# A change to a kernel

A Trainium2 kernel in Tile for eight cores. Each change is traced through the code before it is run; then its result is given, and at the end why.

## The inputs

From the reference program:

~~~python
D_MODEL = 1024
BATCH = 1
SEQ = 128
DEPTH = 2
DEC_BATCH = 1
DEC_SEQ = 256
PAST_LEN = 128
GRID_W = 64
N_HEADS = 8
N_KV_HEADS = 2
HEAD_DIM = 64
ATTN_W = N_HEADS * HEAD_DIM
KV_W = N_KV_HEADS * HEAD_DIM
POOL_WINDOWS = (2, 4, 8, 16)
POOL_GROUPS = len(POOL_WINDOWS)
POOL_GROUP_W = 128
POOL_W = POOL_GROUPS * POOL_GROUP_W
A_IN_W = ATTN_W + 2 * KV_W + POOL_W
MIX_W = ATTN_W + POOL_W
CONV_W = D_MODEL
CONV_K = 3
PEER_HEADS = 8
PEER_NKEYS = 128
PEER_EXPERTS = PEER_NKEYS * PEER_NKEYS
PEER_TOPK = 16
PEER_DK = 128
PEER_BLOCK = 128
Q_BLOCK = 128
ROPE_THETA = 10000.0
N_ATTN_LAYERS = (DEPTH + 1) // 2
N_CONV_LAYERS = DEPTH // 2
EPS = 1e-6
kernel_name = "hybrid_diffusion_attn_pool_conv_peer_step"
_drawn_inputs = setup_float32
def setup_float32(seed: int = 0) -> dict:
    key = jax.random.key(0)
    ks = jax.random.split(key, 24)
    def nrm(k, shape, s):
        return jax.random.normal(k, shape, jnp.float32) * s
    D = D_MODEL
    return {
        "x_prompt": nrm(ks[0], (BATCH, SEQ, D), 1.0),
        "x_sample": nrm(ks[1], (DEC_BATCH, DEC_SEQ, D), 1.0),
        "cache_k": nrm(ks[2], (DEC_BATCH, N_ATTN_LAYERS, PAST_LEN, N_KV_HEADS, HEAD_DIM), 1.0),
        "cache_v": nrm(ks[3], (DEC_BATCH, N_ATTN_LAYERS, PAST_LEN, N_KV_HEADS, HEAD_DIM), 1.0),
        "c": nrm(ks[4], (DEC_BATCH, D), 1.0),
        "c_ctx": nrm(ks[5], (D,), 1.0),
        "mod_w": nrm(ks[6], (DEPTH, D, 6 * D), 0.5 * D ** -0.5),
        "mod_b": nrm(ks[7], (DEPTH, 6 * D), 0.02),
        "norm1_g": 1.0 + nrm(ks[8], (DEPTH, D), 0.02),
        "norm2_g": 1.0 + nrm(ks[9], (DEPTH, D), 0.02),
        "a_in_w": nrm(ks[10], (N_ATTN_LAYERS, D, A_IN_W), D ** -0.5),
        "a_out_w": nrm(ks[11], (N_ATTN_LAYERS, MIX_W, D), MIX_W ** -0.5),
        "q_norm_g": 1.0 + nrm(ks[12], (N_ATTN_LAYERS, HEAD_DIM), 0.02),
        "k_norm_g": 1.0 + nrm(ks[13], (N_ATTN_LAYERS, HEAD_DIM), 0.02),
        "pool_w": nrm(ks[14], (N_ATTN_LAYERS, POOL_GROUPS, POOL_GROUP_W, POOL_GROUP_W), POOL_GROUP_W ** -0.5),
        "pool_scale": 0.5 + nrm(ks[15], (N_ATTN_LAYERS, POOL_W), 0.1),
        "c_in_w": nrm(ks[16], (N_CONV_LAYERS, D, 3 * CONV_W), D ** -0.5),
        "c_conv_w": nrm(ks[17], (N_CONV_LAYERS, CONV_K, CONV_W), CONV_K ** -0.5),
        "c_out_w": nrm(ks[18], (N_CONV_LAYERS, CONV_W, D), CONV_W ** -0.5),
        "peer_wq": nrm(ks[19], (DEPTH, D, PEER_HEADS * 2 * PEER_DK), D ** -0.5),
        "peer_subkeys": nrm(ks[20], (DEPTH, 2, PEER_NKEYS, PEER_DK), PEER_DK ** -0.5),
        "peer_u": nrm(ks[21], (DEPTH, PEER_EXPERTS, D), D ** -0.5),
        "peer_v": nrm(ks[22], (DEPTH, PEER_EXPERTS, D), 0.5),
        "final_g": 1.0 + nrm(ks[23], (D,), 0.02),
    }
def setup_float32(seed=0):
    import zlib
    import numpy as np
    out = dict(_drawn_inputs(seed))
    spreads = {}
    factors = {'cache_k': 3.857,
     'cache_v': 3.38,
     'norm1_g': 2.959,
     'norm2_g': 3.024,
     'q_norm_g': 8.0,
     'k_norm_g': 2.819,
     'final_g': 2.918}
    for name, (base, spread) in spreads.items():
        noise = np.random.default_rng([zlib.crc32(name.encode()), seed]).standard_normal(out[name].shape)
        drawn = base * np.exp(spread * noise) if base else spread * noise
        out[name] = __import__('jax').numpy.asarray(drawn.astype(out[name].dtype))
    for name, factor in factors.items():
        out[name] = (out[name] * factor).astype(out[name].dtype)
    return out
def setup_inputs():
    return {k: jnp.asarray(v).astype(jnp.bfloat16) for k, v in setup_float32(0).items()}
~~~

## The kernel

This version passes the check below. Parts that the changes do not touch are left out, as marked.

~~~python
import numpy as np
from concourse import mybir, bass
BF = mybir.dt.bfloat16
F32 = mybir.dt.float32
F16 = mybir.dt.float16
I32 = mybir.dt.int32
OP = mybir.AluOpType
AF = mybir.ActivationFunctionType
AX = mybir.AxisListType
SH = ("core_a", "core_b", "hbm")
GROUPS = [list(range(8))]
EPS = 1e-6
# ... lines 13 to 54 left out
    for g, win in enumerate((2, 4, 8, 16)):
# ... lines 56 to 63 left out
def _body(tc, ins, outs):
    nc = tc.nc
    V, S, P, T = nc.vector, nc.scalar, nc.gpsimd, nc.tensor
    pid = nc.partition_id()
    rope_c = nc.inline_tensor(_rope_tables(), "rope_tab")
    band_c = nc.inline_tensor(_bands(), "band_tab")
    NT = (16, 32)
    NA = (128, 256)
    A, B = 0, 1
# ... lines 73 to 81 left out
    def next_phase(outs_, n):
        if phase[0] is not None:
            phase[0].close()
        phase[0] = Phase(outs_, n) if n else None
# ... lines 86 to 89 left out
    def gate(dma, on):
        tc.add_manual_dep(dma.ins, on.ins.name,
                          mybir.DependencyInfo(mybir.DependencyClass.Sync, mybir.DependencyReason.DATA))
# ... lines 93 to 96 left out
                f()
    with tc.sbuf_pool(name="sb", bufs=1) as sb, \
            tc.sbuf_pool(name="wk", bufs=2) as wk, \
            tc.psum_pool(name="ps", bufs=1) as ps:
# ... lines 101 to 109 stand in the diff
        rows = {}
        def addrows(key, ap, n):
            nonlocal r0
            S.dma_start(out=vrow[r0:r0 + n, :], in_=ap)
# ... lines 114 to 121 left out
        ma = {l: sb.tile([128, 8, 12], F32, name=f"ma{l}") for l in range(2)}
        mixr, halls, hks = {}, {}, {}
        def rx_mix(l):
            for s in (B, A):
                mixr[s] = sb.tile([128, 8, NT[s]], F16, name=f"mixr{l}{s}", tag=f"mixr{s}")
            return [flat(mixr[s]) for s in (B, A)]
        def rx_hall(l, n):
            for s in (B, A):
                halls[l, n, s] = sb.tile([128, 8, 8, NT[s]], F16, name=f"hall{l}{n}{s}", tag=f"hall{n}{s}")
            return [flat(halls[l, n, s]) for s in (B, A)]
        def rx_hk(l, s):
            hks[s] = sb.tile([128, 3, NT[s]], F16, name=f"hk{l}{s}", tag=f"hk{s}")
            return [flat(hks[s])]
        next_phase([flat(ma[0])] + rx_mix(0) + rx_hall(0, 1) + rx_hk(0, B), 6)
        m0p = tc.sbuf_pool(name="m0", bufs=1)
        m0 = m0p.__enter__()
        xt = m0.tile([128, 3, 1024], BF, name="xt")
        addrows("mod_b", ins["mod_b"].rearrange("l (m p) -> (l m) p", p=128), 12)
        addrows("n1", ins["norm1_g"].rearrange("l (k p) -> (l k) p", p=128), 16)
        addrows("n2", ins["norm2_g"].rearrange("l (k p) -> (l k) p", p=128), 16)
        addrows("fg", ins["final_g"].rearrange("(k p) -> k p", p=128), 8)
        addrows("cw", ins["c_conv_w"][0], 3)
        def uvt(name):
            return sb.tile([128, 2048], BF, name=name, tag="uv", bufs=16)
        def load_modw(l):
            r = []
            for c in range(3):
                mw = uvt(f"modw{l}_{c}")[:].rearrange("p (k c) -> p k c", k=8)
                nc.sync.dma_start(out=mw, in_=ins["mod_w"][l].rearrange("(k p) c -> p k c", p=128)[
# ... lines 151 to 166 stand in the diff
                        channel_multiplier=1)
        identh = sb.tile([128, 128], F16, name="identh")
        V.tensor_copy(identh[:], ident[:])
        ones = sb.tile([128, 128], BF, name="ones")
        V.memset(ones[:], 1.0)
        nrange = sb.tile([128, 1], F32, name="nrange")
        V.memset(nrange[:], -VAL_RANGE / 2)
        def preload(func):
            S.activation(warm[:], one_a[:], func)
        cp_ = pt([128, 16], BF, "tr", "cp_")
        T.transpose(cp_[:], crow[:], ident[0:16, 0:16])
        cvec = sb.tile([128, 16], F32, name="cvec")
        V.tensor_copy(cvec[:], cp_[:])
        sg = sb.tile([128, 16], F32, name="sg")
        S.activation(sg[:], cvec[:], AF.Exp, scale=-1.0)
        V.tensor_scalar(sg[:], sg[:], 1.0, None, OP.add)
        V.reciprocal(sg[:], sg[:])
        sc = sb.tile([128, 8, 2], F16, name="sc")
        V.tensor_tensor(sc[:].rearrange("p k s -> p s k"), cvec[:].rearrange("p (s k) -> p s k", s=2),
                        sg[:].rearrange("p (s k) -> p s k", s=2), OP.mult)
        vp = pt([128, 128], BF, "tr", "vp")
        T.transpose(vp[:], vrow[:], ident[:])
        vec = sb.tile([128, 128], F32, name="vec")
# ... lines 190 to 192 left out
        V.tensor_scalar(vec[:, rows["n1"]:rows["fg"] + 8], vec[:, rows["n1"]:rows["fg"] + 8], 32.0, None, OP.mult)
        def rsq(out, in_, n):
            w = in_.shape[-1]
            v = wk.tile([128, w], F32, name="rsv", tag=f"rsv{w}")
            V.tensor_scalar(v[:], in_, n * EPS, None, OP.add)
# ... lines 198 to 213 stand in the diff
            for n, key in ((0, "n1"), (1, "n2")):
                i = V.scalar_tensor_tensor(sca[:, n], mv[:, 3 * n + 1], 1.0,
                                       vcol(key, 8 * l, 8 * l + 8).unsqueeze(2).to_broadcast([128, 8, 2]),
                                       OP.add, OP.mult)
            mods[l] = (mv, sca)
            return i
        def mvec(l, t, s):
            mv, sca = mods[l]
            src = sca[:, t // 3] if t % 3 == 1 else mv[:, t]
            return src[:, :, s:s + 1].to_broadcast([128, 8, NT[s]])
        preload(AF.Sqrt)
# ... lines 225 to 243 stand in the diff
        band = m0.tile([128, 640], F16, name="band")
        nc.sync.dma_start(out=band[:], in_=band_c[bass.ds(pid // 2, 1)].rearrange("a p f -> (a p) f"))
        poolw = m0.tile([128, 64], BF, name="poolw")
        nc.sync.dma_start(out=poolw[:], in_=ins["pool_w"][0, 0])
        pscb = m0.tile([128, 1], BF, name="pscb")
        nc.sync.dma_start(out=pscb[64:128, :], in_=ins["pool_scale"].rearrange("a p -> p a"))
# ... lines 250 to 285 stand in the diff
        iota = sb.tile([128, 256], I32, name="iota")
        P.iota(iota[:], pattern=[[0, 2], [1, 128]], base=0, channel_multiplier=0)
        hT = m0.tile([128, 8, 384], F16, name="hT")
        mod0_done = late["m0"]
        mv0, sca0 = mods[0]
        zps = {t: pt([128, 320], F32, "mm", f"zp{t}") for t in (1, 2, 0)}
        def hmod(eng, k, a, b, s):
            if eng == "S":
                S.activation(hT[:, k, a:b], hps[k][:, a:b], AF.Identity, scale=sca0[:, 0, k, s:s + 1],
                             bias=mv0[:, 0, k, s:s + 1])
            else:
                V.tensor_scalar(hT[:, k, a:b], hps[k][:, a:b], sca0[:, 0, k, s:s + 1], mv0[:, 0, k, s:s + 1], OP.mult,
                                OP.add)
        for ts in ((1, 2), (0,)):
            for k in range(8):
                hmod("SV"[k % 2], k, ts[0] * 128, ts[-1] * 128 + 128, int(ts[0] > 0))
# ... lines 302 to 307 stand in the diff
        ckh = m0.tile([128, 64], F16, name="ckh")
        V.tensor_copy(ckh[:], ckv[:, 0, :])
        V.tensor_copy(vh[:, 3, :], ckv[:, 1, :])
        pending = []
        def flush():
            while pending:
                pending.pop(0)()
        def u_units(l, engs):
            uts, uns = [], {}
            def load(c, on=None):
                un = sb.tile([128, 2, 1024], BF, name=f"un{l}_{c}", tag="un", bufs=3)
                d = nc.sync.dma_start(out=un[:], in_=ins["peer_u"][l, c * 256:c * 256 + 256].rearrange(
                    "(j p) d -> p j d", p=128))
                gate(d, on or last["i"])
                uns[c] = un
            def unit(c, j, eng):
                if j == 0:
                    uts.append(uvt(f"ut{l}_{c}")[:].rearrange("p (j k e) -> p j k e", j=2, k=8))
                un, ut = uns[c], uts[c]
                up = pt([128, 8, 128], BF, "tr", "up")
                for k in range(8):
                    T.transpose(up[:, k, :], un[:, j, k * 128:k * 128 + 128], ident[:])
                if eng == "V":
                    V.tensor_copy(ut[:, j], up[:])
                else:
                    S.copy(ut[:, j], up[:])
                if j == 1 and c + 3 < 8:
                    pending.append(lambda: load(c + 3))
            return [(lambda c=i // 2, j=i % 2, e=engs[i % len(engs)]: unit(c, j, e)) for i in range(16)], \
                (lambda j: uts[j // 2][:, j % 2]), load
# ... lines 338 to 344 left out
        def scorew_units(l, wq, sk, eng):
            skT = sb.tile([128, 2, 128], BF, name=f"skT{l}", tag="skT")
            wqT = uvt(f"wqT{l}")[:].rearrange("p (a k e) -> p a k e", a=2, k=8)
            ws = sb.tile([128, 8, 256], F16, name=f"ws{l}", tag="ws")
# ... lines 349 to 353 left out
            def skt():
                skp = pt([128, 2, 128], BF, "tr", "skp")
# ... lines 356 to 358 left out
            def wqt(a):
                wp = pt([128, 8, 128], BF, "tr", "wp")
# ... lines 361 to 363 left out
            def wsu(k):
                wsp = pt([128, 2, 2, 128], F32, "tr", "wsp")
# ... lines 366 to 368 left out
                copy(ws[:, k:k + 2, :], wsp[:].rearrange("p j a e -> p j (a e)"))
            return [skt, lambda: wqt(0), lambda: wqt(1)] + [(lambda k=k: wsu(k)) for k in range(0, 8, 2)], ws
        def load_v(l, c, vts, on):
            vt = uvt(f"vt{l}_{c}")[:].rearrange("p (j d) -> p j d", j=2)
            gate(nc.sync.dma_start(out=vt, in_=ins["peer_v"][l, c * 256:c * 256 + 256].rearrange(
                "(j p) d -> p j d", p=128)), on)
            vts += [vt[:, 0], vt[:, 1]]
        wq0, sk0 = scorew_load(0, mod0_done)
        sw0, ws0 = scorew_units(0, wq0, sk0, "S")
        uu0, uts0, uload = u_units(0, "S")
# ... lines 379 to 390 stand in the diff
            gate(nc.sync.dma_start(out=mw, in_=ins["mod_w"][1].rearrange("(k p) c -> p k c", p=128)[
                :, :, c * 256:c * 256 + 256]), last["i"])
            modw1.append(mw)
        cin = sb.tile([128, 8, 3, 128], BF, name="cin")
        def load_cin(j):
            gate(nc.sync.dma_start(out=cin[:, :, j, :], in_=ins["c_in_w"][0].rearrange("(k p) c -> p k c", p=128)[
                :, :, bass.ds(pid * 128 + j * 1024, 128)]), last["i"])
        load_cin(0)
        vts0, vts1 = [], []
        for_u0 = iter(uu0)
        def fill(it, n=1):
            for _ in range(n):
                f = next(it, None)
                if f:
                    f()
        sqs = m0.tile([128, 6, 64], F32, name="sqs")
        s7 = m0.tile([128, 6], F32, name="s7")
        r7 = m0.tile([128, 6], F32, name="r7")
        qk = m0.tile([128, 3, 2, 64], F32, name="qk")
        qh = m0.tile([128, 3, 2, 64], F16, name="qh")
        ph = m0.tile([128, 3, 128], F16, name="ph")
        t1 = m0.tile([128, 2, 2, 64], F32, name="t1")
        t2 = m0.tile([128, 2, 2, 64], F32, name="t2")
        for t in (1, 2, 0):
# ... lines 415 to 422 stand in the diff
        qn(1)
        qn(2)
        preload(AF.Exp)
# ... lines 426 to 432 stand in the diff
        o6 = t2[:].rearrange("p t a (s h f) -> p (t a s) h f", s=2, h=2)
        for h in range(2):
            V.tensor_tensor(o6[:, :, h], q6[:, :, 1 - h], g6[:, :, h], OP.mult)
        V.tensor_tensor(qh[:, 1:3], t1[:], t2[:], OP.add)
        qT = m0.tile([64, 384], F16, name="qT")
        kT = m0.tile([64, 512], F16, name="kT")
        qkb = pt([64, 640], F16, "sc", "qkb")
        T.transpose(qkb[:, 512:640], ckh[:], identh[:])
        for t in (1, 2):
            T.transpose(qkb[:, t * 128 - 128:t * 128], qh[:, t, 0, :], identh[:])
# ... lines 443 to 448 stand in the diff
        mx = m0.tile([128, 3], F32, name="mx")
        zs = m0.tile([128, 3], F32, name="zs")
        pr = m0.tile([128, 3, 384], F16, name="pr")
        pT = m0.tile([128, 896], F16, name="pT")
        sps = {}
        def scores(t):
            ks, n = (0, 128) if t == 0 else (128, 384)
            sps[t] = sp = pt([128, 512], F32, "mm", "sp")
            T.matmul(sp[:, 0:n], lhsT=qT[:, t * 128:t * 128 + 128], rhs=kT[:, ks:ks + n], start=True, stop=True)
        def soft(t):
            n = 128 if t == 0 else 384
            V.tensor_reduce(mx[:, t:t + 1], sps[t][:, 0:n], AX.X, OP.max, negate=True)
            S.activation(pr[:, t, 0:n], sps[t][:, 0:n], AF.Exp, bias=mx[:, t:t + 1], accum_out=zs[:, t:t + 1])
        def soft2(t):
            n = 128 if t == 0 else 384
            V.reciprocal(zs[:, t:t + 1], zs[:, t:t + 1])
            V.tensor_scalar(pr[:, t, 0:n], pr[:, t, 0:n], zs[:, t:t + 1], None, OP.mult)
        scores(1)
        scores(2)
        for a in range(2):
            T.transpose(qka[:, a * 128:a * 128 + 128], qh[:, 0, a, :], identh[:])
# ... lines 470 to 475 left out
        soft(0)
        soft2(2)
        dp = pt([128, 384], F32, "g", "dp")
        T.matmul(dp[:, 0:128], lhsT=ph[:, 0, :], rhs=band[:, 0:128], start=True, stop=True)
# ... lines 480 to 488 stand in the diff
                T.transpose(ptb[:, kt, (t - 1) * 128:t * 128], pr[:, t, kt * 128:kt * 128 + 128], identh[:])
        V.tensor_copy(pT[:, 128:512], ptb[:].rearrange("p a b -> p (a b)")[:, 0:384])
        S.copy(pT[:, 512:896], ptb[:].rearrange("p a b -> p (a b)")[:, 384:768])
        yp = pt([128, 384], F32, "g", "yp")
        T.matmul(yp[64:128, :], lhsT=poolw[:], rhs=dT[:], start=True, stop=True)
        mixs = {s: sb.tile([128, 8, NT[s]], F16, name=f"mixs{s}", tag=f"mixs{s}") for s in (B, A)}
        S.activation(mixs[B][64:128], yp[64:128, 128:384].rearrange("p (s t) -> p s t", s=8), AF.Copy,
                     scale=psc[64:128, :])
        soft2(0)
        opb = pt([128, 256], F32, "mm", "opb")
# ... lines 499 to 505 left out
        preload(AF.Sqrt)
        pta = pt([128, 128], F16, "sc", "pta")
        T.transpose(pta[:], pr[:, 0, 0:128], identh[:])
        V.tensor_copy(pT[:, 0:128], pta[:])
        opa = pt([128, 128], F32, "mm", "opa")
        T.matmul(opa[0:64, :], lhsT=vh[:, 0, :], rhs=pT[:, 0:128], start=True, stop=True)
        S.activation(mixs[A][64:128], yp[64:128, 0:128].rearrange("p (s t) -> p s t", s=8), AF.Copy,
                     scale=psc[64:128, :])
        V.tensor_copy(mixs[A][0:64], opa[0:64, :].rearrange("p (s t) -> p s t", s=8))
        mix_exch(A, mixs[A])
        xp_ = pt([128, 8, 48], BF, "sc", "xp_")
# ... lines 517 to 520 left out
        def xtile(s, name):
            return sb.tile([128, 8, NT[s]], F32, name=f"x{name}{s}", tag=f"x{s}", bufs=2)
        for s in (B, A):
            x[s] = xtile(s, "0")
            x0_done = V.tensor_copy(x[s][:], xp_[:, :, off[s]:off[s] + NT[s]])
        def ftile(s, name, dt=F32):
            return wk.tile([128, 8, NT[s]], dt, name=name, tag=f"{name}{s}", bufs=1)
        def gated_add(s, l, t, src, name):
            o = ftile(s, "go")
            V.tensor_tensor(o[:], src, mvec(l, t, s), OP.mult)
# ... lines 531 to 543 stand in the diff
            V.tensor_tensor(q[:], x[s][:], x[s][:], OP.mult)
            P.tensor_tensor(xa[:], x[s][:], gain_, OP.mult)
            return xa, q
        def rsq_newton(out, in_, n, w):
            v = wk.tile([128, w], F32, name="rnv", tag=f"rnv{w}", bufs=1)
            y = wk.tile([128, w], F32, name="rny", tag=f"rny{w}", bufs=1)
            a = wk.tile([128, w], F32, name="rna", tag=f"rna{w}", bufs=1)
            V.tensor_scalar(v[:], in_, n * EPS, None, OP.add)
            V.tensor_scalar(y[:].bitcast(I32), v[:].bitcast(I32), 1, None, OP.logical_shift_right)
            V.tensor_scalar(y[:].bitcast(I32), y[:].bitcast(I32), -1.0, float(0x5f3759df), OP.mult, OP.add)
            for i in range(3):
                V.scalar_tensor_tensor(a[:], y[:], -0.5, y[:], OP.mult, OP.mult)
                V.tensor_tensor(a[:], a[:], v[:], OP.mult)
# ... lines 557 to 563 stand in the diff
            if newton:
                rsq_newton(r[:], np_[:], 1024, n)
            else:
                rsq(r[:], np_[:], 1024)
            rb = r[:].unsqueeze(1).to_broadcast([128, 8, n])
            if shift is None:
                V.tensor_tensor(out, xa[:], rb, OP.mult)
            else:
                V.tensor_tensor(xa[:], xa[:], rb, OP.mult)
                return V.tensor_tensor(out, xa[:], shift, OP.add)
        hall = {}
        def norm_a_l(s, l, n):
            return norm_a(s, mvec(l, 3 * n + 1, s))
        def norm_gather(s, l, n, xa, q, newton=False):
            hs = ftile(s, "hs", F16)
            last["i"] = norm_b(s, xa, q, hs[:], mvec(l, 3 * n, s), newton)
            hall[s] = halls[l, n, s]
            exch(hall[s][:], hs[:], repeat="R p k t -> S p k R t")
        rt = {}
        def score_mm(s, ws):
            rt[s] = []
            for t in range(NA[s] // 128):
                sp = pt([128, 256], F32, "sc", "rsp")
                for k in range(8):
                    T.matmul(sp[:], lhsT=hall[s][:, k].rearrange("p r t -> p (r t)")[:, t * 128:t * 128 + 128],
                             rhs=ws[:, k, :], start=(k == 0), stop=(k == 7))
                rt[s].append(sp)
        def topk(s):
# ... lines 592 to 629 left out
        def decode(s):
            nt = NA[s] // 128
            K16 = rt[s]
            ki16 = K16[:].bitcast(I32)
            dec = wk.tile([128, 2, nt, 16], I32, name="dec", tag=f"dec{s}", bufs=1)
            qv = wk.tile([128, nt, 16], I32, name="qv", tag=f"qv{s}", bufs=1)
            V.tensor_scalar(qv[:], ki16, VAL_BITS, None, OP.logical_shift_right)
            e = wk.tile([128, nt, 16], F32, name="e", tag=f"e{s}", bufs=1)
            th = wk.tile([128, nt, 16], F32, name="th", tag=f"th{s}", bufs=1)
            S.activation(th[:], qv[:], AF.Tanh, scale=0.5 / VAL_ONE, bias=nrange[:])
            V.tensor_scalar(dec[:, 0], ki16, 7, 127, OP.logical_shift_right, OP.bitwise_and)
            V.tensor_scalar(dec[:, 1], ki16, 127, None, OP.bitwise_and)
            tt = wk.tile([128, nt, 3, 16], F16, name="tt", tag=f"tt{s}", bufs=1)
            V.tensor_copy(tt[:, :, 0:2, :].rearrange("p t j k -> p j t k"), dec[:])
            V.tensor_scalar(e[:], th[:], -1.0, 1.0, OP.mult, OP.add)
            V.reciprocal(e[:], e[:])
            V.scalar_tensor_tensor(e[:], th[:], 1.0, e[:], OP.add, OP.mult)
            z = wk.tile([128, nt], F32, name="z", tag=f"z{s}", bufs=1)
            V.tensor_reduce(z[:], e[:], AX.X, OP.add)
            V.reciprocal(z[:], z[:])
            V.tensor_tensor(tt[:, :, 2, :], e[:], z[:].unsqueeze(2).to_broadcast([128, nt, 16]), OP.mult)
            rt[s] = tt
        def hk_exch(s, l):
            nt = NA[s] // 128
            tp = pt([48, NA[s]], F16, "tr", "tp")
            for t in range(nt):
                T.transpose(tp[:, t * 128:t * 128 + 128], rt[s][:, t].rearrange("p j k -> p (j k)"), identh[:])
            ts = wk.tile([48, NA[s]], F16, name="ts", tag=f"ts{s}", bufs=1)
            V.tensor_copy(ts[:], tp[:])
            exch(hks[s][:], ts[:], rearrange="R (j k) (S t) -> S (R k) j t", sizes=dict(k=16))
        oab = {}
        def onehot(s, c):
            oa = pp.tile([128, 128, 16], F16, name="oa", tag="oa", bufs=2)
            ob = pp.tile([128, 128, 16], F16, name="ob", tag="ob", bufs=2)
            def bc(j):
                return hks[s][:, j, c * 16:c * 16 + 16].unsqueeze(1).to_broadcast([128, 128, 16])
            V.tensor_tensor(ob[:], ramp[:], bc(1), OP.is_equal)
            V.tensor_tensor(oa[:], ramp[:], bc(0), OP.is_equal)
            V.tensor_tensor(oa[:], oa[:], bc(2), OP.mult)
            oab[s, c] = (oa, ob)
        gsds = {}
        def gate_mm(s, c, n4):
# ... lines 672 to 675 left out
            gp = pt([128, 4, 128], F32, "g", "gp")
# ... lines 677 to 702 left out
        def wmul(s, c):
            sl = slice(c * 16, c * 16 + 16)
            for j in range(0, 16, 8):
                a = acts[s][:, j:j + 8, :, sl].rearrange("p j r n -> p r j n")
                V.tensor_tensor(a, a, grs[s, c][:, :, j:j + 8, :], OP.mult)
        yrs = {}
        CD = (4, 2)
        def v_step(s, vts, l):
            cur = {}
            cd = CD[s]
            def step(d):
                c, i = d // cd, d % cd
                if i == 0:
                    cur["ys"] = sb.tile([128, 8, cd, NT[s]], F16, name=f"ys{s}", tag=f"ys{s}", bufs=2)
                ys = cur["ys"]
                vp = pt([128, NA[s]], F32, "mm", "vpp")
# ... lines 719 to 722 left out
                flush()
# ... lines 724 to 727 left out
        def ysum_mm(s, cs):
            if cs[0] == 0:
                yrs[s, "p"] = pt([128, 8, NT[s]], F32, "sc", f"ysum{s}")
            ysum = yrs[s, "p"]
            cd = CD[s]
            for c in cs:
                for r in range(8):
                    T.matmul(ysum[:, cd * c:cd * c + cd, :], lhsT=identh[:], rhs=yrs[s][c][:, r], start=(r == 0),
                             stop=(r == 7))
        def ysum_x(s, l):
# ... lines 738 to 764 stand in the diff
        vo = m0.tile([128, 2, 64], BF, name="vo")
        ko = m0.tile([128, 2, 64], BF, name="ko")
# ... lines 767 to 780 stand in the diff
        ppp = tc.sbuf_pool(name="pp", bufs=1, reuse_waits="tile")
        pp = ppp.__enter__()
        wo1 = sb.tile([128, 8, 1024], BF, name="wo1", tag="wo")
        def load_wo1(q):
            gate(nc.sync.dma_start(out=wo1[:, 2 * q:2 * q + 2, :], in_=ins["c_out_w"][0].rearrange(
                "(r p) d -> p r d", p=128)[:, 2 * q:2 * q + 2, :]), last["i"])
        def gq(s, c, a, b):
            def f():
                for n4 in range(a, b):
                    gate_mm(s, c, n4)
                if b == 4:
                    gate_ex(s, c)
            return f
        def join(*ds):
            r = {}
            for d in ds:
# ... lines 797 to 799 left out
        def gphase(l):
            if l == 0:
                return rx_gr(0) + rx_hk(0, A) + rx_y(0, B) + [flat(ma[1])], 9
            fas.update({s: sb.tile([NT[s], 8, 1024], BF, name=f"fa{s}", tag="wo") for s in (B,)})
            return rx_gr(1) + rx_hk(1, A) + rx_y(1, B) + rx_y(1, A) + [flat(fas[B])], 11
# ... lines 805 to 830 stand in the diff
        def load_wq1b():
            load_wq1()
            sw, late["ws1"] = scorew_units(1, *late["wq"], "V")
            late["sw"] += sw
        def sw1():
            late["sw"].pop(0)()
        run(8, v_step(B, vts0, 0), join(a_gates(), {
            0: [lambda: load_modw1(2), load_wq1b],
# ... lines 839 to 841 left out
            4: [lambda: load_wo1(1), lambda: modulation(1, modw1), sw1],
            5: [lambda: load_wo1(2), sw1, lambda: fill(for_u1)],
            6: [lambda: load_wo1(3), sw1, lambda: fill(for_u1), lambda: modulation_b(1)],
            7: [sw1, lambda: fill(for_u1, 2), lambda: uload1(2)],
        }))
        next_phase(rx_y(0, A) + rx_hall(1, 0) + rx_mix(1) + rx_hall(1, 1) + rx_hk(1, B), 9)
        run(8, v_step(A, vts0, 0), {
            0: [lambda: ysum_mm(B, (0, 1, 2)), sw1, sw1],
            1: [lambda: ysum_mm(B, (3,)), lambda: ysum_x(B, 0), lambda: nq.update({B: norm_a_l(B, 1, 0)})],
            3: [lambda: norm_gather(B, 1, 0, *nq[B])],
        })
        cps = {}
        def conv_mm(s):
            cps[s] = []
            for j in (1, 2, 0):
                cp = pt([128, NA[s]], F32, "mm", f"cp{j}")
# ... lines 858 to 860 left out
                cps[s].append(cp)
        def conv_rest(s):
            n = NA[s]
            gcs = pp.tile([128, n], F32, name="gcs", tag=f"gcs{s}")
            S.copy(gcs[:], cps[s][0][:])
            ups = pp.tile([128, n + 2], F32, name="ups", tag=f"ups{s}")
            V.memset(ups[:], 0.0)
            V.tensor_tensor(ups[:, 1:n + 1], gcs[:], cps[s][1][:], OP.mult)
            cy = pp.tile([128, n], F32, name="cy", tag=f"cy{s}")
            V.tensor_scalar(cy[:], ups[:, 0:n], vcol("cw", 0, 1), None, OP.mult)
            V.scalar_tensor_tensor(cy[:], ups[:, 1:n + 1], vcol("cw", 1, 2), cy[:], OP.mult, OP.add)
            V.scalar_tensor_tensor(cy[:], ups[:, 2:n + 2], vcol("cw", 2, 3), cy[:], OP.mult, OP.add)
            mixc = sb.tile([128, 8, NT[s]], F16, name=f"mixc{s}", tag=f"mixs{s}")
            V.tensor_tensor(mixc[:], cps[s][2][:].rearrange("p (r t) -> p r t", r=8),
                            cy[:].rearrange("p (r t) -> p r t", r=8), OP.mult)
            mix_exch(s, mixc)
        conv_mm(B)
        conv_rest(B)
        ysum_mm(A, (0, 1))
        ysum_x(A, 0)
# ... lines 881 to 901 stand in the diff
            nq[s] = norm_a(s, vcol("fg", 0, 8).unsqueeze(2).to_broadcast([128, 8, NT[s]]))
        def final_b(s):
            fn = ftile(s, "fn", BF)
            norm_b(s, *nq[s], fn[:], None)
            n = NT[s]
            fp = pt([n, 1024], BF, "tr", "fp")
            for k in range(8):
                T.transpose(fp[:, k * 128:k * 128 + 128], fn[:, k, :], ident[:])
            fs = sb.tile([n, 1024], BF, name=f"fs{s}", tag="un", bufs=3)
            V.tensor_copy(fs[:], fp[:])
            if s == A:
                fas[A] = sb.tile([n, 8, 1024], BF, name="faA", tag="wo")
                next_phase([flat(fas[A])], 1)
# ... lines 915 to 917 left out
        run(8, v_step(A, vts1, 1), {
# ... lines 919 to 922 left out
        ysum_mm(A, (0, 1))
        ysum_x(A, 1)
        final_a(A)
        final_b(A)
        next_phase([], 0)
        ppp.__exit__(None, None, None)
~~~

## The check

Each version is built for the chip and then run in the instruction-level simulator with its race detector on. The run must end, and the outputs must be finite and agree with the reference within bounds. A version can fail by a data race, a semaphore race, a deadlock, NaN or inf, wrong values, a read of memory that it has not written, or a refusal by the build. The simulator fills memory that was never written with NaN and refuses most reads of bytes that still belong to an earlier tile. Tile gives a tile its slot at its first write; tiles of one tag take their slots in the order in which the code first writes them, while other ready work may be reordered; a deadlock over slots is found when the kernel is built.

## Change 1, to the kernel above

~~~diff
--- before.py
+++ after.py
@@ -101,9 +101,13 @@
         banks = {"mm": 3, "tr": 2, "sc": 2, "g": 1}
         def pt(shape, dt, tag, name):
             return ps.tile(shape, dt, tag=tag, name=name, bufs=banks[tag])
+        one_a = sb.tile([128, 1], F32, name="one_a")
+        V.memset(one_a[:], 0.0)
+        warm = sb.tile([128, 1], F32, name="warm")
         crow = sb.tile([16, 128], BF, name="crow")
         nc.sync.dma_start(out=crow[0:8, :], in_=ins["c_ctx"].rearrange("(k p) -> k p", p=128))
         S.dma_start(out=crow[8:16, :], in_=ins["c"][0].rearrange("(k p) -> k p", p=128))
+        S.activation(warm[:], one_a[:], AF.Exp)
         vrow = sb.tile([128, 128], BF, name="vrow")
         V.memset(vrow[:], 0.0)
         r0 = 0
@@ -151,16 +155,13 @@
                     :, :, c * 256:c * 256 + 256])
                 r.append(mw)
             return r
+        for t in (1, 2):
+            nc.sync.dma_start(out=xt[:, t, :], in_=ins["x_sample"][0, t * 128 - 128:t * 128, :])
+        nc.sync.dma_start(out=xt[:, 0, :], in_=ins["x_prompt"][0])
         modw0 = load_modw(0)
-        nc.sync.dma_start(out=xt[:, 1:3, :], in_=ins["x_sample"][0].rearrange("(t p) d -> p t d", p=128))
-        nc.sync.dma_start(out=xt[:, 0, :], in_=ins["x_prompt"][0])
         grow = m0.tile([1, 128], BF, name="grow")
         S.dma_start(out=grow[:, 0:64], in_=ins["q_norm_g"][:, :])
         S.dma_start(out=grow[:, 64:128], in_=ins["k_norm_g"][:, :])
-        one_a = sb.tile([128, 1], F32, name="one_a")
-        V.memset(one_a[:], 0.0)
-        warm = sb.tile([128, 1], F32, name="warm")
-        S.activation(warm[:], one_a[:], AF.Exp)
         ident = sb.tile([128, 128], BF, name="ident")
         V.memset(ident[:], 0.0)
         P.affine_select(ident[:], ident[:], pattern=[[-1, 128]], compare_op=OP.not_equal, fill=1.0, base=0,
@@ -198,16 +199,20 @@
             S.activation(v[:], v[:], AF.Sqrt)
             V.reciprocal(out, v[:])
         mods, late = {}, {}
-        def modulation(l, modw):
-            mp = pt([128, 6, 2], F32, "sc", f"mp{l}")
-            for m in range(6):
+        def modulation_mm(l, modw, mp, ms):
+            for m in ms:
                 for k in range(8):
                     T.matmul(mp[:, m, :], lhsT=modw[m // 2][:, k, (m % 2) * 128:(m % 2) * 128 + 128], rhs=sc[:, k, :],
                              start=(k == 0), stop=(k == 7))
+        def modulation_x(l, mp):
             mine = sb.tile([128, 6, 2], F32, name=f"mine{l}")
             late["mine"] = V.tensor_tensor(mine[:], mp[:],
                             vcol("mod_b", 6 * l, 6 * l + 6).unsqueeze(2).to_broadcast([128, 6, 2]), OP.add)
             exch(ma[l][:], mine[:].rearrange("p m s -> p (m s)"), repeat="R p f -> S p R f")
+        def modulation(l, modw):
+            mp = pt([128, 6, 2], F32, "sc", f"mp{l}")
+            modulation_mm(l, modw, mp, range(6))
+            modulation_x(l, mp)
         def modulation_b(l):
             mv = ma[l][:].rearrange("p r (m s) -> p (r m) s", s=2).rearrange("p (t k) s -> p t k s", k=8)
             sca = sb.tile([128, 2, 8, 2], F32, name=f"sca{l}")
@@ -225,19 +230,34 @@
         ss = m0.tile([128, 3], F32, name="ss")
         rst = m0.tile([128, 3], F32, name="rst")
         xs = xt[:].bitcast(F16)
-        modulation(0, modw0)
-        rope = m0.tile([128, 2, 2, 64], F32, name="rope")
-        nc.sync.dma_start(out=rope[:], in_=rope_c[:])
         win = m0.tile([128, 8, 320], BF, name="win")
         wino = m0.tile([128, 8, 128], BF, name="wino")
         aw = ins["a_in_w"][0].rearrange("(k p) c -> p k c", p=128)
         kv = pid // 4
-        for o, cols in ((0, bass.ds(pid * 64, 64)), (64, bass.ds(kv * 64 + 512, 64)),
-                        (128, bass.ds(kv * 64 + 640, 64))):
-            gate(nc.sync.dma_start(out=win[:, :, o:o + 64], in_=aw[:, :, cols]), late["mine"])
+        for o, cols in ((0, bass.ds(pid * 64, 64)), (64, bass.ds(kv * 64 + 512, 64))):
+            nc.sync.dma_start(out=win[:, :, o:o + 64], in_=aw[:, :, cols])
+        wz = pt([128, 128], F32, "mm", "wz")
+        for _ in range(16):
+            T.matmul(wz[:], lhsT=ones[:], rhs=ones[:], start=True, stop=True)
+        hps = []
+        for k in range(8):
+            if k % 2 == 0:
+                hp = pt([128, 2, 384], F16, ("tr", "tr", "sc", "g")[k // 2], f"hp{k}")
+            hps.append(hp[:, k % 2, :])
+        mp0 = pt([128, 6, 2], F32, "sc", "mp0")
+        for i, t in enumerate((1, 2, 0)):
+            junk = m0.tile([128, 1024], BF, name="junk", tag="junk", bufs=2)
+            S.activation(junk[:], xt[:, t, :], AF.Square, accum_out=ss[:, t:t + 1])
+            rsq(rst[:, t:t + 1], ss[:, t:t + 1], 1024)
+            V.tensor_scalar(xs[:, t, :], xt[:, t, :], rst[:, t:t + 1], None, OP.mult)
+            for k in range(8):
+                T.transpose(hps[k][:, t * 128:t * 128 + 128], xs[:, t, k * 128:k * 128 + 128], identh[:])
+            modulation_mm(0, modw0, mp0, (2 * i, 2 * i + 1))
+        modulation_x(0, mp0)
+        gate(nc.sync.dma_start(out=win[:, :, 128:192], in_=aw[:, :, bass.ds(kv * 64 + 640, 64)]), late["mine"])
         nc.sync.dma_start(out=win[:, :, 192:320], in_=aw[:, :, bass.ds(pid // 2 * 128 + 768, 128)])
-        for o, cols in ((0, bass.ds(576 - kv * 64, 64)), (64, bass.ds(704 - kv * 64, 64))):
-            nc.sync.dma_start(out=wino[:, :, o:o + 64], in_=aw[:, :, cols])
+        rope = m0.tile([128, 2, 2, 64], F32, name="rope")
+        nc.sync.dma_start(out=rope[:], in_=rope_c[:])
         ckv = m0.tile([128, 2, 64], BF, name="ckv")
         nc.sync.dma_start(out=ckv[:, 0, :], in_=ins["cache_k"][0, 0, :, 0, :])
         nc.sync.dma_start(out=ckv[:, 1, :], in_=ins["cache_v"][0, 0, :, 0, :])
@@ -250,36 +270,23 @@
         xo = m0.tile([48, 1024], BF, name="xo")
         nc.sync.dma_start(out=xo[0:16, :], in_=ins["x_prompt"][0, bass.ds(pid * 16, 16), :])
         nc.sync.dma_start(out=xo[16:48, :], in_=ins["x_sample"][0, bass.ds(pid * 32, 32), :])
+        late["m0"] = modulation_b(0)
         gp = pt([128, 128], F32, "sc", "gp")
         T.matmul(gp[:], lhsT=ones[0:1, :], rhs=grow[:], start=True, stop=True)
         gain = m0.tile([128, 2, 64], F32, name="gain")
-        V.tensor_copy(gain[:, 0, :], gp[:, 0:64])
-        V.tensor_scalar(gain[:, 1, :], gp[:, 64:128], 8.0, None, OP.mult)
         gc = m0.tile([128, 2, 2, 64], F32, name="gc")
         gs = m0.tile([128, 2, 2, 64], F32, name="gs")
-        for t in range(2):
-            P.tensor_tensor(gc[:, t], gain[:], rope[:, t, 0:1, :].to_broadcast([128, 2, 64]), OP.mult)
-            for a in range(2):
-                g4 = gain[:, a].rearrange("p (s h f) -> p s h f", s=2, h=2)
-                o4 = gs[:, t, a].rearrange("p (s h f) -> p s h f", s=2, h=2)
-                r4 = rope[:, t, 1].rearrange("p (s h f) -> p s h f", s=2, h=2)
-                for h in range(2):
-                    P.tensor_tensor(o4[:, :, h], g4[:, :, 1 - h], r4[:, :, h], OP.mult)
-        for t in (1, 2, 0):
-            junk = m0.tile([128, 1024], BF, name="junk", tag="junk", bufs=2)
-            S.activation(junk[:], xt[:, t, :], AF.Square, accum_out=ss[:, t:t + 1])
-            rsq(rst[:, t:t + 1], ss[:, t:t + 1], 1024)
-            V.tensor_scalar(xs[:, t, :], xt[:, t, :], rst[:, t:t + 1], None, OP.mult)
-            if t == 1:
-                late["m0"] = modulation_b(0)
-        hps = []
-        for k in range(8):
-            if k % 2 == 0:
-                hp = pt([128, 2, 384], F16, ("tr", "tr", "sc", "g")[k // 2], f"hp{k}")
-            hps.append(hp[:, k % 2, :])
-        for t in (1, 2, 0):
-            for k in range(8):
-                T.transpose(hps[k][:, t * 128:t * 128 + 128], xs[:, t, k * 128:k * 128 + 128], identh[:])
+        def gains():
+            V.tensor_copy(gain[:, 0, :], gp[:, 0:64])
+            V.tensor_scalar(gain[:, 1, :], gp[:, 64:128], 8.0, None, OP.mult)
+            for t in range(2):
+                P.tensor_tensor(gc[:, t], gain[:], rope[:, t, 0:1, :].to_broadcast([128, 2, 64]), OP.mult)
+                for a in range(2):
+                    g4 = gain[:, a].rearrange("p (s h f) -> p s h f", s=2, h=2)
+                    o4 = gs[:, t, a].rearrange("p (s h f) -> p s h f", s=2, h=2)
+                    r4 = rope[:, t, 1].rearrange("p (s h f) -> p s h f", s=2, h=2)
+                    for h in range(2):
+                        P.tensor_tensor(o4[:, :, h], g4[:, :, 1 - h], r4[:, :, h], OP.mult)
         ramp = sb.tile([128, 128, 16], F16, name="ramp")
         P.iota(ramp[:], pattern=[[1, 128], [0, 16]], base=0, channel_multiplier=0,
                allow_small_or_imprecise_dtypes=True)
@@ -302,6 +309,9 @@
                 for t in ts:
                     T.matmul(zps[t][:], lhsT=hT[:, k, t * 128:t * 128 + 128], rhs=win[:, k, :],
                              start=(k == 0), stop=(k == 7))
+        gains()
+        for o, cols in ((0, bass.ds(576 - kv * 64, 64)), (64, bass.ds(704 - kv * 64, 64))):
+            nc.sync.dma_start(out=wino[:, :, o:o + 64], in_=aw[:, :, cols])
         psc = m0.tile([128, 1], F32, name="psc")
         V.tensor_copy(psc[64:128, :], pscb[64:128, :])
         vh = m0.tile([128, 4, 64], F16, name="vh")
@@ -379,12 +389,12 @@
         last = {"i": mod0_done}
         uload(0)
         uload(1)
+        uload(2)
         wo0 = sb.tile([128, 8, 1024], BF, name="wo0", tag="wo")
         for h in range(2):
             gate(nc.sync.dma_start(out=wo0[64 * h:64 * h + 64],
                                    in_=ins["a_out_w"][0, 512 * h:512 * h + 512].rearrange("(r p) d -> p r d", p=64)),
                  mod0_done)
-        uload(2)
         modw1 = []
         def load_modw1(c):
             mw = uvt(f"modw1_{c}")[:].rearrange("p (k c) -> p k c", k=8)
@@ -415,8 +425,8 @@
             S.activation(sqs[:, 2 * t:2 * t + 2].rearrange("p a d -> p (a d)"), zps[t][:, 0:128], AF.Square)
         V.tensor_reduce(s7[:], sqs[:], AX.X, OP.add)
         sw0[0]()
+        rsq(r7[:], s7[:], 64)
         sw0[1]()
-        rsq(r7[:], s7[:], 64)
         def qn(t):
             V.tensor_tensor(qk[:, t], zps[t][:, 0:128].rearrange("p (a d) -> p a d", a=2),
                             r7[:, 2 * t:2 * t + 2].unsqueeze(2).to_broadcast([128, 2, 64]), OP.mult)
@@ -426,7 +436,6 @@
         for t in (1, 2, 0):
             S.copy(ph[:, t, :], zps[t][:, 192:320])
             S.copy(vh[:, t, :], zps[t][:, 128:192])
-        sw0[2]()
         V.tensor_tensor(t1[:], qk[:, 1:3], gc[:], OP.mult)
         q6 = qk[:, 1:3].rearrange("p t a (s h f) -> p (t a s) h f", s=2, h=2)
         g6 = gs[:].rearrange("p t a (s h f) -> p (t a s) h f", s=2, h=2)
@@ -443,6 +452,7 @@
             T.transpose(qkb[:, t * 128 + 128:t * 128 + 256], qh[:, t, 1, :], identh[:])
         V.tensor_copy(qT[:, 128:384], qkb[:, 0:256])
         S.copy(kT[:, 128:512], qkb[:, 256:640])
+        sw0[2]()
         qn(0)
         V.tensor_tensor(qh[:, 0], qk[:, 0], gain[:], OP.mult)
         qka = pt([64, 256], F16, "sc", "qka")
@@ -480,9 +490,9 @@
         for kt in range(2):
             T.matmul(dp[:, 128:384], lhsT=ph[:, 1 + kt, :], rhs=band[:, 128 + kt * 256:384 + kt * 256],
                      start=(kt == 0), stop=(kt == 1))
-        fill(for_u0, 1)
         dT = m0.tile([128, 384], F16, name="dT")
         S.copy(dT[:], dp[:])
+        fill(for_u0, 1)
         ptb = pt([128, 3, 256], F16, "sc", "ptb")
         for t in (1, 2):
             for kt in range(3):
@@ -531,13 +541,16 @@
             xn = xtile(s, name)
             V.tensor_tensor(xn[:], x[s][:], o[:], OP.add)
             x[s] = xn
-        def outproj(s, wo, l):
-            yp = pt([128, 8, NT[s]], F32, "sc", f"oy{s}")
+        oys = {}
+        def outproj_mm(s, wo, l):
+            oys[s] = yp = pt([128, 8, NT[s]], F32, "g" if s == A else "sc", f"oy{s}")
             for d in range(8):
                 for r in range(8):
                     T.matmul(yp[:, d, :], lhsT=wo[:, r, d * 128:d * 128 + 128], rhs=mixr[s][:, r, :], start=(r == 0),
                              stop=(r == 7))
-            gated_add(s, l, 2, yp[:], f"m{l}")
+        def outproj_x(s, l):
+            gated_add(s, l, 2, oys[s][:], f"m{l}")
+            nq[s] = norm_a_l(s, l, 1)
         def norm_a(s, gain_):
             xa = ftile(s, "xa")
             q = ftile(s, "nq", BF)
@@ -557,7 +570,7 @@
                 V.scalar_tensor_tensor(out if i == 2 else y[:], a[:], 1.5, y[:], OP.add, OP.mult)
         def norm_b(s, xa, q, out, shift, newton=False):
             n = NT[s]
-            np_ = pt([128, n], F32, "sc", "np_")
+            np_ = pt([128, n], F32, "g" if s == A else "sc", "np_")
             for k in range(8):
                 T.matmul(np_[:], lhsT=ones[:], rhs=q[:, k, :], start=(k == 0), stop=(k == 7))
             r = wk.tile([128, n], F32, name="nr", tag=f"nr{s}")
@@ -738,27 +751,6 @@
             gated_add(s, l, 5, yrs[s, "p"][:], f"v{l}")
         nq = {}
         last["i"] = x0_done
-        load_cin(1)
-        load_cin(2)
-        outproj(B, wo0, 0)
-        flush()
-        nq[B] = norm_a_l(B, 0, 1)
-        sw0[3]()
-        sw0[4]()
-        outproj(A, wo0, 0)
-        norm_gather(B, 0, 1, *nq[B])
-        sw0[5]()
-        sw0[6]()
-        nq[A] = norm_a_l(A, 0, 1)
-        flush()
-        fill(for_u0, 1)
-        norm_gather(A, 0, 1, *nq[A])
-        flush()
-        fill(for_u0, 1)
-        score_mm(B, ws0)
-        topk(B)
-        fill(for_u0, 1)
-        flush()
         ok = m0.tile([128, 64], F32, name="ok")
         oks = m0.tile([128, 64], F32, name="oks")
         so = m0.tile([128, 1], F32, name="so")
@@ -767,14 +759,33 @@
         zpo = pt([128, 128], F32, "mm", "zpo")
         for k in range(8):
             T.matmul(zpo[:], lhsT=hT[:, k, 0:128], rhs=wino[:, k, :], start=(k == 0), stop=(k == 7))
+        outproj_mm(B, wo0, 0)
+        flush()
         S.copy(vo[:, 1, :], zpo[:, 64:128])
         S.copy(vo[:, 0, :], vh[:, 0, :])
         S.copy(ok[:], zpo[:, 0:64])
         S.activation(oks[:], zpo[:, 0:64], AF.Square, accum_out=so[:])
+        outproj_x(B, 0)
         P.tensor_tensor(ko[:, 0, :], qk[:, 0, 1, :], gain[:, 1, :], OP.mult)
         rsq(so[:], so[:], 64)
         V.scalar_tensor_tensor(ko[:, 1, :], ok[:], so[:], gain[:, 1, :], OP.mult, OP.mult)
+        outproj_mm(A, wo0, 0)
+        norm_gather(B, 0, 1, *nq[B])
+        outproj_x(A, 0)
+        sw0[3]()
+        sw0[4]()
+        sw0[5]()
+        sw0[6]()
+        norm_gather(A, 0, 1, *nq[A])
         preload(AF.Gelu)
+        fill(for_u0, 1)
+        flush()
+        fill(for_u0, 1)
+        score_mm(B, ws0)
+        topk(B)
+        fill(for_u0, 2)
+        flush()
+        load_cin(1)
         nc.sync.dma_start(out=outs[2][0, 0], in_=ko[:])
         nc.sync.dma_start(out=outs[3][0, 0], in_=vo[:])
         m0p.__exit__(None, None, None)
@@ -805,26 +816,27 @@
         fas = {}
         def peer_u(l, uts, ws, vts, units, extra):
             run(16, u_step(B, uts), join(extra[0], {
-                4: [lambda: decode(B)],
-                5: [lambda: hk_exch(B, l), lambda: next_phase(*gphase(l)), lambda: onehot(B, 0), lambda: onehot(B, 1)],
-                9: [lambda: score_mm(A, ws), lambda: topk(A)],
-                11: [gq(B, 0, 0, 1)], 12: [gq(B, 0, 1, 2)], 13: [gq(B, 0, 2, 3)], 14: [gq(B, 0, 3, 4)],
-                15: [gq(B, 1, 0, 1)],
+                4: [lambda: score_mm(A, ws)],
+                5: [lambda: decode(B), lambda: topk(A)],
+                8: [lambda: hk_exch(B, l), lambda: next_phase(*gphase(l)), lambda: onehot(B, 0), lambda: onehot(B, 1)],
+                12: [gq(B, 0, 0, 1)], 13: [gq(B, 0, 1, 2)], 14: [gq(B, 0, 2, 3)], 15: [gq(B, 0, 3, 4)],
             }, {j: [lambda: fill(units)] for j in range(16)},
                 {2 * i: [lambda c=c: load_v(l, c, vts, last["i"])]
                  for i, c in enumerate(range(len(vts) // 2, 8))}))
             run(16, u_step(A, uts), join({
-                0: [gq(B, 1, 1, 2)], 1: [gq(B, 1, 2, 3)], 2: [lambda: decode(A)], 3: [gq(B, 1, 3, 4)],
-                4: [lambda: hk_exch(A, l)], 6: [lambda: wmul(B, 0), lambda: wmul(B, 1), lambda: onehot(A, 0)],
+                0: [gq(B, 1, 0, 1)], 2: [gq(B, 1, 1, 2)], 4: [gq(B, 1, 2, 3)], 6: [gq(B, 1, 3, 4)],
+                7: [lambda: decode(A)], 10: [lambda: hk_exch(A, l)],
+                12: [lambda: wmul(B, 0), lambda: wmul(B, 1), lambda: onehot(A, 0)],
             }, extra[1]))
         def a_gates():
-            return {0: [lambda: preload(AF.Sqrt)], 1: [gq(A, 0, 0, 2)], 2: [gq(A, 0, 2, 4)], 4: [lambda: wmul(A, 0)]}
+            return {0: [lambda: preload(AF.Sqrt)], 1: [gq(A, 0, 0, 1)], 2: [gq(A, 0, 1, 2)], 3: [gq(A, 0, 2, 3)],
+                    4: [gq(A, 0, 3, 4)], 6: [lambda: wmul(A, 0)]}
         def load_wq1():
             late["wq"] = scorew_load(1, last["i"])
-        uu1, uts1, uload = u_units(1, "S")
+        uu1, uts1, uload = u_units(1, "VSSVSVSVSSSSSSSS")
         uload1 = uload
         peer_u(0, uts0, ws0, vts0, for_u0, ({}, {
-            8: [lambda: load_modw1(0)], 12: [lambda: load_modw1(1)],
+            2: [lambda: load_cin(2)], 8: [lambda: load_modw1(0)], 13: [lambda: load_modw1(1)],
         }))
         for_u1 = iter(uu1)
         late["sw"] = []
@@ -881,21 +893,24 @@
         nq[A] = norm_a_l(A, 1, 0)
         fill(for_u1, 1)
         norm_gather(A, 1, 0, *nq[A])
+        outproj_mm(B, wo1, 1)
+        outproj_x(B, 1)
         fill(for_u1, 1)
-        outproj(B, wo1, 1)
-        nq[B] = norm_a_l(B, 1, 1)
+        flush()
+        norm_gather(B, 1, 1, *nq[B])
         conv_mm(A)
-        norm_gather(B, 1, 1, *nq[B])
+        conv_rest(A)
         flush()
-        conv_rest(A)
-        preload(AF.Gelu)
         fill(for_u1, 3)
         score_mm(B, late["ws1"])
+        outproj_mm(A, wo1, 1)
+        outproj_x(A, 1)
+        fill(for_u1, 2)
+        norm_gather(A, 1, 1, *nq[A])
+        preload(AF.Gelu)
         topk(B)
-        peer_u(1, uts1, late["ws1"], vts1, for_u1, ({
-            1: [lambda: outproj(A, wo1, 1), lambda: nq.update({A: norm_a_l(A, 1, 1)})],
-            3: [lambda: norm_gather(A, 1, 1, *nq[A], newton=True)],
-        }, {}))
+        flush()
+        peer_u(1, uts1, late["ws1"], vts1, for_u1, ({}, {}))
         run(8, v_step(B, vts1, 1), a_gates())
         fss = {}
         def final_a(s):
~~~

### Trace

1. Hunks in order.
 - `one_a`, `warm` and the first Exp move up. The `xt` loads become three, ahead of `modw0`.
 - `modulation` splits into `modulation_mm` and `modulation_x`.
 - The prologue: the first two `win` loads lose their gate; `wz` (tag mm) takes 16 warm-up matmuls; `hps` (tr, tr, sc, g) and `mp0` (sc) interleave per token tile; `rope` loads later.
 - `gains()` collects the gain work and runs after the `zps` loop, as do the `wino` loads.
 - `uload(2)`, `rsq(r7)`, `sw0[2]` and one `fill` shift.
 - `outproj` splits; `oy` and `np_` for A go to tag g.
 - The block before `m0p.__exit__` is reordered; `load_cin(2)` goes into `peer_u`.
 - `peer_u` and `a_gates` step numbers change; layer 1 engines become a 16-letter string.
 - Layer 1 `outproj`/`norm_gather` of A leave `peer_u`.

2. First writers of moved names. `V.memset(one_a[:], 0.0)` stands before `S.activation(warm[:], one_a[:], AF.Exp)`. `ones` is set by `V.memset(ones[:], 1.0)` before the `wz` matmuls; `identh` is copied before the transposes. `sc` and `vec` precede `modulation_mm` and `modulation_x`. `late` is created before `late["mine"]` and `late["m0"]`. All three `xt` rows are still loaded.

3. PSUM in the prologue: mm 3, tr 2, sc 2, g 1, eight banks. Tag tr: `cp_`, `vp` are read out, then hp0, hp2. Tag sc: hp4 and `mp0` fill both slots. Tag g: hp6. Can `gp` (sc) block for ever? `mp0` is freed by `late["mine"] = V.tensor_tensor(mine[:], mp[:], ...)`, emitted before the `gp` matmul and needing nothing from `gp`. `gp` then lives until `gains()`, and hp4 is freed by `hmod`, which does not need `gains()`. The next sc user, `qkb`, comes after both. No cycle here.

4. `wz` and `zps`: `wz` takes one mm slot and has no reader, so its last matmul ends it. zp1, zp2 take the others and zp0 follows it on the same engine.

5. Does interleaving damage accumulation in `mp0`? The Trainium skill's PSUM page says `first_mm` clears bits over the whole bank. For i=0 m is 0,1; i=1 gives 2,3; i=2 gives 4,5. Each m runs k=0..7 to the stop before the next start, and the transposes write other banks. Finished sums keep their data: only bits clear.

6. In-place scaling: for t=1, Square reads `xt[:, 1]`, `rst` follows, then `V.tensor_scalar(xs[:, t, :], xt[:, t, :], ...)` overwrites same-width elements, then the transposes read. Tile draws these edges. `hmod` reads columns 128:384, all written at t=1,2, then 0:128 written at t=0.

7. Gate on the sync queue: `win[:, :, 128:192]` waits for `mine`, which needs `modw0` and `mod_b`, both requested earlier. The two ungated loads write columns 0:128 of a fresh tile. `win` is complete before `zps` in dependency order. The printed lines give no backward wait.

8. `gains()`: `rope` is loaded before it, `gp` written before it, and `gain`, `gc`, `gs` are first read at `t1` and `qh[:, 0]`, after it. GpSimd touches only SBUF operands there; the PSUM reads are VectorE's. `wino` is read first by `zpo`, later.

9. Tag g with one bank, layer 0: hp6, dp (read by `dT`), pool `yp` (read into `mixs[B]`, `mixs[A]`), oyA, np_A, then gate `gp`. oyA ends at `outproj_x(A, 0)`, before `norm_gather(A, ...)`; np_A ends inside `norm_b`. Layer 1: np_A, oyA, np_A, each consumed before the next. The final np_A follows `a_gates`, whose last gate is step 4. Code order is also consumption order.

10. Tag sc in layer 1, from `outproj_mm(B, wo1, 1)` on: oyB, np_B, then the two `rsp` tiles of `score_mm(B)`. Both slots stay held until `topk(B)`, while `outproj_mm(A)` and `norm_gather(A)` run between. Would those need sc? The new lines choose `"g" if s == A else "sc"`, so they do not. `score_mm(A)` at step 4 needs one slot, freed by the earlier `topk(B)`. The body of `topk` is left out.

11. Names: `nq[s] = norm_a_l(s, l, 1)` inside `outproj_x` uses `nq = {}`, assigned before the first call; `oys` is made before its use. `x`, `xa`, `nq` tags are per s, and each `nq` pair is consumed by `norm_gather` before it is replaced.

12. Exchange counts. First phase 6: ma, mix B and A, hall B and A, hk B. All come before `next_phase(*gphase(l))` at step 8. Phase of 9: y A twice, hall0 two, mix two, hall1 two, hk B one; hall1 A is now sent before `peer_u`. `gphase(0)`: three gates, hk A, four y B, ma1: 9. `gphase(1)`: 3+1+4+2+1 = 11. Gates start at step 12, after the phase opens at 8. The Phase class itself is left out.

13. `peer_u` order. `decode(B)` at 5 precedes `topk(A)`; `hk_exch(B)` at 8 precedes both `onehot`s. gq(B,0) runs 12..15; gq(B,1) at A's steps 0,2,4,6; `decode(A)` 7, `hk_exch(A)` 10, `onehot(A,0)` 12. `oa`/`ob` have two slots: B's pair, with A's taking one freed by the finished B gates. `wmul(B,·)` at 12 precedes `v_step(B)`; `wmul(A,0)` at 6 follows the gate at 4 and precedes `v_step(A)`.

14. Could an added `fill` need an unloaded `un`? Unit n=2c+6 needs the load queued by unit 2c+1, flushed. With x units done in layer 0, a `flush()` follows `outproj_mm(B)`; units x, flush, x+1, then x+2 and x+3. Only one unit runs before, so x is 1 and unit x+3 reads the tile that `uload(2)` loads. Layer 1 with y: y, y+1, flush, flush, y+2..y+4, y+5, y+6. Here y is 4: unit y+6 needs y+1's load, already flushed; y+5 needs y−1's. Each load takes a slot whose reader is already emitted. Running ahead also keeps `uts` ready for `u_step`.

15. Tag uv, 16 slots: 8 `ut0` plus 8 `vt0` fill it; `modw0` and `wqT0` are over. `modw1_0` comes at A's step 8, when `ut0_0` to `ut0_3` have had their last readers; `modw1_1` at 13. In layer 1, 8 `vt0` + 3 `modw1` + `wq1` + `wqT1` + 2 `ut1` is 15; the extra units run after `v_step(A)` has used `vt0`. Tag wo: `wo1` has its last reader before `gphase(1)` makes `fa`, now earlier than before.

16. `cin`: slice 1 is loaded before `peer_u`, slice 2 at A's step 2, both before `conv_mm`; their gates name earlier instructions. The engine string has 16 letters for 16 units, and `V.tensor_copy(ut[:, j], up[:])` is a legal PSUM read. No large tile is added.

17. Weighing: no fault followed to a failure. The riskiest new access is oyA/np_A in the single g bank while sc holds the `rsp` pair; `"g" if s == A else "sc"` with the intervening gated add closes it. What is left is the unprinted `topk`, `exch` and `Phase`. The forecast is that the version will pass.

Verdict before the run: it passes the check (chance of passing: 83 in 100).

### Result

The version passed the check.

## Why change 1 passed

A near version deadlocked:

~~~text
concourse.bass_interp.DeadlockException: Deadlock detected!
Tile oy0_2435 (needed by I-2436, InstMatmult from kernel.py::549) is waiting for a slot of tag 'sc' of pool 'ps' (bufs=2); all of that tag's slots are held by rsp_2417, rsp_2426.
If the tiles on a line above must be live at the same time, raise bufs= for their tag or give some of them another tag.
Core 0, ins I-2437, InstMatmult from kernel.py::549 deadlocked waiting for instruction I-2436, InstMatmult from kernel.py::549 to start in instruction I-2437
Core 0, ins I-2438, InstMatmult from kernel.py::549 deadlocked waiting for instruction I-2437, InstMatmult from kernel.py::549 to start in instruction I-2438
[cut]
~~~

From that version to this one:

~~~diff
--- before.py
+++ after.py
@@ -544,5 +544,5 @@
         oys = {}
         def outproj_mm(s, wo, l):
-            oys[s] = yp = pt([128, 8, NT[s]], F32, "sc", f"oy{s}")
+            oys[s] = yp = pt([128, 8, NT[s]], F32, "g" if s == A else "sc", f"oy{s}")
             for d in range(8):
                 for r in range(8):
@@ -571,5 +571,5 @@
         def norm_b(s, xa, q, out, shift, newton=False):
             n = NT[s]
-            np_ = pt([128, n], F32, "sc", "np_")
+            np_ = pt([128, n], F32, "g" if s == A else "sc", "np_")
             for k in range(8):
                 T.matmul(np_[:], lhsT=ones[:], rhs=q[:, k, :], start=(k == 0), stop=(k == 7))
~~~

The place most at risk is the layer 1 stretch between `score_mm(B, late["ws1"])` and `topk(B)`. The code gives tag `sc` two banks (`"sc": 2`). `score_mm(B)` creates one `rsp` tile per 128 columns, and `NA[B]` is 256, so two `rsp` tiles take both. Before `topk(B)` the code now runs `outproj_mm(A, wo1, 1)`, `outproj_x(A, 1)` and `norm_gather(A, 1, 1, *nq[A])`, which need banks for `oy0` and `np_`.

`"g" if s == A else "sc"` in `outproj_mm` and in `norm_b` sends both to tag `g`. There `oy0` is consumed by the gated add before `np_` is first written, so one bank is enough.

The near version kept `"sc"` in both places. Its message names the pair: `oy0_2435` waits for a slot of `sc`, "all of that tag's slots are held by rsp_2417, rsp_2426". The consumer that would free them is likely `topk(B)`, written later; its body is left out. The likely cycle is that VectorE's gated add waits for `oy0` while `topk(B)` stands behind it.

The deciding rule comes from the message, the slot order and the engine order that `tc.manual_schedule()` fixes in this kernel: a tile gets its slot at its first write, and when all slots of its tag are held, at least one holder's last use must not stand, in that fixed order, behind work that needs the waiting tile. `np_` of A on `sc` would meet the same two holders; that alone was not run.

On a chip. No chip run of this version is shown, and a pass in the simulator leaves that open.

The trace in hindsight. The forecast was right, and by the real cause. Step 10 decided it: two `rsp` tiles hold both `sc` banks until `topk(B)`, and A's tiles use `g`. Step 9 supplies the other half, one `g` bank consumed in turn.

Step 8 is false in "`gain`, `gc`, `gs` are first read at `t1` and `qh[:, 0]`": `gain` is first read inside `gains()` by the `P.tensor_tensor` calls, and `gs` is first read through `g6` in the write of `t2`. Only `gc` is first read at `t1`. The order still holds.

Steps 10, 12 and 15 rested partly on left-out lines: the body of `topk`, three receivers for `rx_gr`, and the reads in `u_step`. The pass settles the doubts about `topk`, `exch` and `Phase` for the simulator's check only.

To carry over. When a change moves PSUM work between the matmuls that fill a tag's slots and the code that reads them out, count the tag's live tiles there and, if they hold all its slots, raise `bufs=` for the tag if a bank is free, put the code that reads them out ahead of the moved work, or check that the moved tiles use another tag with a free bank.
